# A change to a kernel

A Trainium2 kernel in Tile. Each change is traced through the code before it is run; then its result is given, and at the end why.

## The inputs

From the reference program:

~~~python
D_MODEL = 1024
BATCH = 1
SEQ = 512
DEPTH = 2
EXPAND = 2
D_INNER = EXPAND * D_MODEL
CHUNK = 128
NORM_EPS = 1e-6
S5_WIDTH = D_INNER // 2
S5_GROUP = 16
S5_GROUPS = S5_WIDTH // S5_GROUP
S5_STATE = 64
SSD_WIDTH = D_INNER - S5_WIDTH
SSD_HEAD_DIM = 64
SSD_HEADS = SSD_WIDTH // SSD_HEAD_DIM
SSD_GROUPS = 2
SSD_REP = SSD_HEADS // SSD_GROUPS
SSD_STATE = 128
SSD_CONV = 4
SSD_CONV_DIM = SSD_WIDTH + 2 * SSD_GROUPS * SSD_STATE
AB_PROJ = D_INNER + S5_WIDTH + SSD_CONV_DIM + SSD_HEADS
RET_HEADS = 4
RET_QK_DIM = D_MODEL // RET_HEADS
RET_V_DIM = D_INNER // RET_HEADS
RET_PROJ = 2 * RET_HEADS * RET_QK_DIM + 2 * D_INNER
ROPE_BASE = 10000.0
N_EVEN = (DEPTH + 1) // 2
N_ODD = DEPTH // 2
kernel_name = 's5_ssd_retention_hybrid'
F32 = jnp.float32
_first_inputs = setup_inputs
_narrow_inputs = setup_inputs
~~~

The reference program's inputs, by name, type and shape:

~~~text
x: float32 [1, 512, 1024]
layer_norm_w: float32 [2, 1024]
ab_w_in: float32 [1, 1024, 4624]
s5_lam_re: float32 [1, 64, 64]
s5_lam_im: float32 [1, 64, 64]
s5_log_dt: float32 [1, 64]
s5_b_re: float32 [1, 64, 64, 16]
s5_b_im: float32 [1, 64, 64, 16]
s5_c_re: float32 [1, 64, 16, 64]
s5_c_im: float32 [1, 64, 16, 64]
s5_d: float32 [1, 1024]
s5_glu_w: float32 [1, 1024, 1024]
s5_glu_b: float32 [1, 1024]
ssd_conv_w: float32 [1, 4, 1536]
ssd_conv_b: float32 [1, 1536]
ssd_dt_bias: float32 [1, 16]
ssd_a_log: float32 [1, 16]
ssd_d: float32 [1, 16]
ssd_norm_w: float32 [1, 1024]
ab_w_out: float32 [1, 2048, 1024]
ret_w_in: float32 [1, 1024, 6144]
ret_gn_w: float32 [1, 2048]
ret_gn_b: float32 [1, 2048]
ret_w_out: float32 [1, 2048, 1024]
final_norm_w: float32 [1024]
~~~

## The kernel

This version passes the check below. Parts that the changes do not touch are left out, as marked.

~~~python
import math
from contextlib import ExitStack, contextmanager
import numpy as np
import concourse.bass as bass
import concourse.tile as tile
from concourse import mybir
from concourse.masks import make_identity
from concourse._compat import with_exitstack
F32 = mybir.dt.float32
F32R = mybir.dt.float32r
I32 = mybir.dt.int32
AF = mybir.ActivationFunctionType
ALU = mybir.AluOpType
P = 128
SEQ = 512
D = 1024
KD = D // P
EPS = 1e-6
NC4 = SEQ // P
T5 = 8
NK = SEQ // T5
BUFS = {'x': 16, 'v': 17, 'm': 20, 's': 4, 'p': 5, 'f': 8}
POOL_P = ((1, 1), (2, 1), (3, 1))
WARM = 11
SILU_Z = (4, 1, 9, 10, 6, 11, 0, 15, 12, 14, 13, 5)
GELU_P = ()
AX, AZ = 200, 600
DEC_ACT = ()
SQ_POOL = 5
KEEP = (2, 3)
POOL_Z = (7,)
VEC_X = ((0, 0), (1, 0), (0, 1), (1, 1))
ORDER = """x10 b0 x8 x11 a0 x9 a1 x0 b1 x1 z9 x2 x3 z11 z2 a2 b2 x5 z8 x7 z10 x4 a3 x6 b3 s0 z0 c0 z14 s1
 c1 c2 z1 z3 z15 p0 z4 p1 s2 z12 p4 c3 z5 p2 z13 p6 s3 p3 p7 z6 p5 n0 z7 n1"""
MAGIC = 12582912.0
LOG2E = 1.4426950408889634
LN2_HI = 0.693359375
LN2_LO = -2.12194440e-4
TWO_PI_1 = 6.28125
TWO_PI_2 = 0.0019350051879882812
TWO_PI_3 = 2.0 * math.pi - 6.28125 - 0.0019350051879882812
@with_exitstack
def trunk_kernel(ctx: ExitStack, tc: tile.TileContext, a: dict, out: bass.AP):
    nc = tc.nc
    vec, act, pool, pe, sp = nc.vector, nc.scalar, nc.gpsimd, nc.tensor, nc.sync
    cp = ctx.enter_context(tc.tile_pool(name="cp", bufs=1))
    wq = ctx.enter_context(tc.tile_pool(name="wq", bufs=2))
    hp = ctx.enter_context(tc.tile_pool(name="hp", bufs=1))
    wp = ctx.enter_context(tc.tile_pool(name="wp", bufs=2))
    tp = ctx.enter_context(tc.tile_pool(name="tp", bufs=1))
    sv = ctx.enter_context(tc.tile_pool(name="sv", bufs=1))
    sm = ctx.enter_context(tc.tile_pool(name="sm", bufs=1))
    pp = ctx.enter_context(tc.tile_pool(name="pp", bufs=4, space=bass.MemoryType.PSUM))
    dp = ctx.enter_context(tc.tile_pool(name="dp", bufs=1, space=bass.MemoryType.DRAM))
    def acc(name):
        return pp.tile([P, 512], F32, name=name, tag="acc", bufs=3)
    def aux(name, tag="a"):
        return pp.tile([P, 512], F32, name=name, tag=tag, bufs=2 if tag == "a" else 3)
    def const(name, shape, src=None):
        t = cp.tile(shape, F32, name=name)
        if src is not None:
            sp.dma_start(t, src)
        return t
    wcount = [0]
    wdma = {}
    def after(name):
        return tc.issue_after(wdma[name])
    @contextmanager
    def rank(v):
        old = tc.cur_priority
        tc.cur_priority = v
        yield
        tc.cur_priority = old
    def rank_w():
        wcount[0] += 1
        return rank(-2000000 + 20 * wcount[0])
    def rank_e():
        return rank(-1000000 + 20 * wcount[0])
    def ld_w(src, name, halves=1, ahead=0):
        raw = wp.tile([P, KD, P], F32, name=name + "w", tag="raw", bufs=2)
        with rank(tc.cur_priority - ahead):
            wdma[name] = sp.dma_start(raw, src).ins
        return split_w(raw, name, halves)
    def split_w(raw, name, halves=1):
        h = wq.tile([P, KD, P], F32R, name=name + "h", tag="wh", bufs=2)
        lo = wq.tile([P, KD, P], F32R, name=name + "l", tag="wl", bufs=2)
        n = KD // halves
        with rank_w():
            for k in range(0, KD, n):
                act.activation(h[:, k:k + n], raw[:, k:k + n], AF.Copy)
                vec.tensor_tensor(lo[:, k:k + n], raw[:, k:k + n], h[:, k:k + n].bitcast(F32), op=ALU.subtract)
        return h, lo
    def mm3(ps, w, xh, xl, ks=range(KD), start=True, stop=True):
        wh, wl = w
        ks = list(ks)
        for i, k in enumerate(ks):
            pe.matmul(ps, wh[:, k, :], xh[k], start=start and i == 0, stop=False)
            pe.matmul(ps, wh[:, k, :], xl[k], start=False, stop=False)
            pe.matmul(ps, wl[:, k, :], xh[k], start=False, stop=stop and i == len(ks) - 1)
    def split(src, th, tl):
        act.activation(th, src, AF.Copy)
        vec.tensor_tensor(tl, src, th.bitcast(F32), op=ALU.subtract)
    lnw = const("lnw", [P, 2, KD])
    ident = cp.tile([P, P], F32, name="ident")
    make_identity(nc, ident)
    ones = cp.tile([P, 1], F32, name="ones")
    vec.memset(ones, 1.0)
    def rsqrt_col(parts, n, name):
        r = sm.tile([P, 8], F32, name=name, tag="rs_col", bufs=2)
# ... lines 110 to 114 left out
        vec.tensor_scalar(y.bitcast(I32), ms.bitcast(I32), 1, None, op0=ALU.logical_shift_right)
        vec.tensor_scalar(ms8, ms, -1.0 / 8192, None, op0=ALU.mult)
        vec.tensor_scalar(y.bitcast(I32), y.bitcast(I32), -1.0, 1597463007.0, op0=ALU.mult, op1=ALU.add)
        vec.scalar_tensor_tensor(t, y, y, ms, op0=ALU.mult, op1=ALU.mult)
        vec.scalar_tensor_tensor(u, t, -3.0, y, op0=ALU.add, op1=ALU.mult)
        vec.scalar_tensor_tensor(t, u, u, ms, op0=ALU.mult, op1=ALU.mult)
        vec.scalar_tensor_tensor(y, t, -12.0, u, op0=ALU.add, op1=ALU.mult)
        vec.scalar_tensor_tensor(t, y, y, ms8, op0=ALU.mult, op1=ALU.mult)
        vec.scalar_tensor_tensor(u, t, 768.0 / 8192, y, op0=ALU.add, op1=ALU.mult)
        return u
    def rsqrt_small(y, ss, n, name, w=4):
        ms = sm.tile([P, w], F32, name=name + "ms", tag="rs_ms", bufs=2, padded_shape=[P, 4])
        vec.tensor_scalar(ms, ss, 1.0 / n, EPS, op0=ALU.mult, op1=ALU.add)
        yi = sm.tile([P, w], I32, name=name + "yi", tag="rs_yi", bufs=2, padded_shape=[P, 4])
        vec.tensor_scalar(yi, ms.bitcast(I32), 1, None, op0=ALU.logical_shift_right)
        vec.tensor_scalar(yi, yi, -1.0, 1597463007.0, op0=ALU.mult, op1=ALU.add)
        cur = yi.bitcast(F32)
        for it in range(3):
            t = sm.tile([P, w], F32, name=f"{name}t{it}", tag="rs_t", bufs=2, padded_shape=[P, 4])
            vec.tensor_tensor(t, cur, cur, op=ALU.mult)
            vec.scalar_tensor_tensor(t, t, -0.5, ms, op0=ALU.mult, op1=ALU.mult)
            vec.scalar_tensor_tensor(y, t, 1.5, cur, op0=ALU.add, op1=ALU.mult)
            cur = y
    def rstd(sqs, n, name, bc):
        ps = aux(name + "ps")
        for c in range(NC4):
            for i, s in enumerate(sqs):
                pe.matmul(ps[:, c:c + 1], s[:, c * P:(c + 1) * P], ones,
                          start=i == 0, stop=i == len(sqs) - 1)
        y = sm.tile([P, 4], F32, name=name + "y", tag="rs_y", bufs=4)
        rsqrt_small(y, ps[:, 0:4], n, name)
        pb = aux(name + "pb")
        for c in range(NC4):
            pe.transpose(pb[:, c * P:(c + 1) * P], y[:, c:c + 1].broadcast_to([P, P]), ident)
        act.activation(bc, pb, AF.Copy)
        return y
    def t(tag, name, dt=F32, n=SEQ):
        return (hp if tag in ("x", "m") else tp).tile([P, n], dt, name=name, tag=tag, bufs=BUFS[tag], padded_shape=[P, SEQ + 4 if tag == "p" else SEQ])
    def f(name, shape, dt=F32):
        return tp.tile(shape, dt, name=name, tag="f", bufs=BUFS["f"])
    def big(name, shape):
        return tp.tile(shape, F32, name=name, tag="big", bufs=1)
    hT = []
    def layer0():
        xh, xl, sq = [], [], []
        def proj(src, name, tag="acc", ahead=0):
            ps = acc(name) if tag == "acc" else aux(name, tag)
            mm3(ps, ld_w(src, name, ahead=ahead), xh, xl)
            return ps
        xs = [t("v", f"x{k}") for k in range(KD)]
        warm = aux("warm", "b")
        with rank(-4000000):
            for i in range(WARM):
                pe.matmul(warm[:, 0:P], ones.broadcast_to([P, P]), ones.broadcast_to([P, P]), start=True, stop=True)
            act.activation(sv.tile([P, 1], F32, name="warm_act"), ones, AF.Copy)
        with rank(-3000000):
            sp.dma_start(xs[0], a["xT"][0])
            sp.dma_start(lnw, a["lnw"])
            raw = wp.tile([P, KD, P], F32, name="u0w", tag="raw", bufs=2)
            for h in range(2):
                sp.dma_start(raw[:, 4 * h:4 * h + 4], a["w_u"][0, :, 4 * h:4 * h + 4])
                for k in range(4 * h + 1, 4 * h + 4 + (h == 0)):
                    sp.dma_start(xs[k], a["xT"][k])
            w0 = split_w(raw, "u0", 2)
            raw = wp.tile([P, KD, P], F32, name="u1w", tag="raw", bufs=2)
            for h in range(2):
                sp.dma_start(raw[:, 4 * h:4 * h + 4], a["w_u"][1, :, 4 * h:4 * h + 4])
        with rank(-2500000):
            for k in range(KD):
                w = lnw[:, 0, k:k + 1]
                h, lo = t("x", f"xh{k}", F32R), t("x", f"xl{k}", F32R)
                act.activation(h, xs[k], AF.Identity, scale=w)
                vec.scalar_tensor_tensor(lo, xs[k], w, h.bitcast(F32), op0=ALU.mult, op1=ALU.subtract)
                xh.append(h), xl.append(lo)
        for k in range(KD):
            if k < SQ_POOL:
                pool.tensor_tensor(xs[k], xs[k], xs[k], op=ALU.mult)
            else:
                act.activation(xs[k], xs[k], AF.Square)
            if k:
                pool.tensor_tensor(xs[0], xs[0], xs[k], op=ALU.add)
        rbc = cp.tile([P, SEQ], F32, name="rbc0")
        with rank(-1400000):
            rstd(xs[:1], D, "rs0", rbc)
        u_d = dp.tile([T5, D, NK], F32, name="u_d")
        for m in range(8):
            if m == 2:
                s5 = s5_params()
            if m == 5:
                tri = const("tri", [P, P], a["tri"])
                hpar = const("hpar", [P, 2, 16], a["hpar"])
                cvw = const("cvw", [P, 12, 5], a["cvw"])
                chp = const("chp", [P, 4, KD], a["chp"])
            if m > 1:
                ps = proj(a["w_u"][m], f"u{m}", "b" if 3 <= m < 6 else "acc")
            else:
                ps = acc(f"u{m}")
                mm3(ps, split_w(raw, "u1", 2) if m else w0, xh, xl)
            with rank_e():
                us = t("p", f"us{m}")
                vec.tensor_tensor(us.rearrange("p (t k) -> p t k", t=T5),
                                  ps.rearrange("p (k t) -> p t k", t=T5),
                                  rbc.rearrange("p (k t) -> p t k", t=T5), op=ALU.mult)
                sp.dma_start(u_d[:, m * P:(m + 1) * P, :].rearrange("t c k -> c t k"),
                             us.rearrange("p (t k) -> p t k", t=T5))
        ps_dt = acc("dt")
        raw = wp.tile([P, KD, 64], F32, name="dtw", tag="raw", bufs=2, padded_shape=[P, KD, P])
        sp.dma_start(raw, a["w_dt"])
        wdt = wq.tile([P, KD, 64], F32R, name="dth", tag="wh", bufs=2, padded_shape=[P, KD, P])
        with rank_w():
            act.activation(wdt, raw, AF.Copy)
            vec.tensor_tensor(wdt[:, :, 32:48], raw[:, :, 0:16], wdt[:, :, 0:16].bitcast(F32), op=ALU.subtract)
        for k in range(KD):
            pe.matmul(ps_dt[0:64], wdt[:, k], xh[k], start=k == 0, stop=False)
            pe.matmul(ps_dt[0:64], wdt[:, k], xl[k], start=False, stop=k == KD - 1)
        sA = [P, NC4, 16]
        vT = t("s", "vT")[0:48]
        dtt = t("s", "dtt")[:, 0:384].rearrange("p (i c h) -> p i c h", i=6, c=NC4)
        with rank_e():
            vec.tensor_tensor(vT, ps_dt[0:48], rbc[0:48], op=ALU.mult)
        ps_v = aux("ps_v")
        for c in range(NC4):
            pe.transpose(ps_v[:, c * 48:(c + 1) * 48], vT[:, c * P:(c + 1) * P], ident[0:48, 0:48])
        v = dtt[:, 0]
        pv = ps_v[:, 0:192].rearrange("p (c i) -> p c i", c=NC4)
        vec.tensor_tensor(v, pv[:, :, 0:16], hpar[:, 0, :].unsqueeze(1).broadcast_to(sA), op=ALU.add)
        vec.tensor_tensor(v, v, pv[:, :, 32:48], op=ALU.add)
        e = dtt[:, 1]
        vec.scalar_tensor_tensor(e, v, -1.0, v, op0=ALU.mult, op1=ALU.max)
        act.activation(e, e, AF.Exp, scale=-1.0)
        ea = sv.tile([P, 16], F32, name="ea")
        act.activation(ea, hpar[:, 1, :], AF.Exp)
        s_ = dtt[:, 2]
        vec.tensor_scalar(s_, e, 2.0, None, op0=ALU.add)
        vec.reciprocal(s_, s_)
        vec.tensor_tensor(s_, s_, e, op=ALU.mult)
        z = dtt[:, 3]
        vec.tensor_tensor(z, s_, s_, op=ALU.mult)
# ... lines 253 to 256 left out
        vec.scalar_tensor_tensor(q, q, 1.0, s_, op0=ALU.add, op1=ALU.mult)
        vec.tensor_scalar(v, v, 0.0, None, op0=ALU.max)
        dtn = sv.tile(sA, F32, name="dtn")
        vec.scalar_tensor_tensor(dtn, q, 2.0, v, op0=ALU.mult, op1=ALU.add)
        da = dtt[:, 5]
        vec.scalar_tensor_tensor(da, dtn, -1.0, ea.unsqueeze(1).broadcast_to(sA), op0=ALU.mult, op1=ALU.mult)
        ps_a = aux("ps_a")
        pe.matmul(ps_a[:, 0:64], tri, da.rearrange("p c h -> p (c h)"), start=True, stop=True)
        pe.matmul(ps_a[:, 64:128], ones.broadcast_to([P, P]), da.rearrange("p c h -> p (c h)"), start=True, stop=True)
        nacs = sv.tile(sA, F32, name="nacs")
        vec.tensor_scalar(nacs.rearrange("p c h -> p (c h)"), ps_a[:, 0:64], -1.0, None, op0=ALU.mult)
        dcd = sv.tile([P, 2, NC4, 16], F32, name="dcd")
        ds, cd = dcd[:, 0], dcd[:, 1]
        vec.tensor_tensor(ds.rearrange("p c h -> p (c h)"), ps_a[:, 64:128], nacs.rearrange("p c h -> p (c h)"), op=ALU.add)
        vec.tensor_copy(cd.rearrange("p c h -> p (c h)"), ps_a[:, 64:128])
        dcf = dcd.rearrange("p i c h -> p (i c h)")
        act.activation(dcf, dcf, AF.Exp)
        ps_at = aux("ps_at")
        for c in range(NC4):
            pe.matmul(ps_at[0:16, c * P:(c + 1) * P], da[:, c, :], tri, start=True, stop=True)
        aT = t("s", "aT")[0:16].rearrange("p (c l) -> p c l", c=NC4)
        vec.tensor_copy(aT.rearrange("p c l -> p (c l)"), ps_at[0:16])
        at_d = dp.tile([NC4, 16, P], F32, name="at_d")
        sp.dma_start(at_d.rearrange("c h l -> h c l"), aT)
        s5_setup(s5)
        xbc = [None] * 12
        def conv(m):
            ps = proj(a["w_xbc"][m], f"xbc{m}", ahead=AX)
            with rank_e():
                pad = t("p", f"pad{m}", n=SEQ + 3)
                vec.memset(pad[:, 0:3], 0.0)
                vec.tensor_tensor(pad[:, 3:], ps, rbc, op=ALU.mult)
            g = t("v", f"cva{m}")
            act.activation(g, pad[:, 0:SEQ], AF.Identity, scale=cvw[:, m, 0:1], bias=cvw[:, m, 4:5])
            for j in range(1, 4):
                vec.scalar_tensor_tensor(g, pad[:, j:j + SEQ], cvw[:, m, j:j + 1], g,
                                         op0=ALU.mult, op1=ALU.add)
            act.activation(g, g, AF.Silu)
            xbc[m] = g
        y_d = s5["y_d"]
        prev = [None, None]
        ssdb = []
        def ssd(c):
            if c == 0:
                ssdb.append(big("ssdb", [P, 4, 8, P]))
            sb, yb, bT, cT = ssdb[0], xbc[0:8], xbc[8:10], xbc[10:12]
            cs = slice(c * P, (c + 1) * P)
            ps_cb = aux(f"cb{c}", "b")
            for gr in range(2):
                pe.matmul(ps_cb[:, gr * P:(gr + 1) * P], bT[gr][:, cs], cT[gr][:, cs], start=True, stop=True)
            cbn = t("s", f"cbn{c}").rearrange("p (i g l) -> p i g l", i=2, g=2)
            cbm, bn = cbn[:, 0], cbn[:, 1]
            vec.tensor_tensor(cbm, ps_cb[:, 0:256].rearrange("p (g l) -> p g l", g=2),
                              tri.unsqueeze(1).broadcast_to([P, 2, P]), op=ALU.mult)
            if c < NC4 - 1:
                ps_b = aux(f"pb{c}", "b")
                for gr in range(2):
                    pe.transpose(ps_b[:, gr * P:(gr + 1) * P], bT[gr][:, cs], ident)
                act.activation(bn.rearrange("p g l -> p (g l)"), ps_b[:, 0:256], AF.Copy)
            for gr in range(2):
                hs = slice(8 * gr, 8 * gr + 8)
                xdt = t("v", f"xdt{c}{gr}").rearrange("p (h d) -> p h d", d=64)
                ps_x = aux(f"px{c}{gr}", "b")
                for i in range(4):
                    pe.transpose(ps_x[:, i * P:(i + 1) * P], xbc[4 * gr + i][:, cs], ident)
                vec.tensor_tensor(xdt, ps_x.rearrange("p (h d) -> p h d", d=64),
                                  dtn[:, c, hs].unsqueeze(2).broadcast_to([P, 8, 64]), op=ALU.mult)
                abc = sb[:, 2 * gr]
                sp.dma_start(abc, at_d[c, hs, :].partition_broadcast(P))
                dec = sb[:, 2 * gr + 1]
                for i in range(8):
                    b_ = nacs[:, c, 8 * gr + i:8 * gr + i + 1]
                    if (c, gr) in DEC_ACT:
                        act.activation(dec[:, i, :], abc[:, i, :], AF.Abs, bias=b_)
                    else:
                        vec.tensor_scalar(dec[:, i, :], abc[:, i, :], b_, 0.0, op0=ALU.add, op1=ALU.min)
                act.activation(dec, dec, AF.Exp, scale=-1.0 if (c, gr) in DEC_ACT else 1.0)
                vec.tensor_tensor(dec, dec, cbm[:, gr, :].unsqueeze(1).broadcast_to([P, 8, P]), op=ALU.mult)
                if c < NC4 - 1:
                    xds = t("v", f"xds{c}{gr}")
                    pool.tensor_tensor(xds.rearrange("p (h d) -> p h d", d=64), xdt,
                                       ds[:, c, hs].unsqueeze(2).broadcast_to([P, 8, 64]), op=ALU.mult)
                    ps_s = aux(f"st{c}{gr}", "b")
                    pe.matmul(ps_s, bn[:, gr, :], xds, start=True, stop=True)
                if c > 0:
                    act.activation(abc, abc, AF.Exp)
                    pool.tensor_tensor(abc, abc, cT[gr][:, cs].unsqueeze(1).broadcast_to([P, 8, P]), op=ALU.mult)
                ps_y = aux(f"y{c}{gr}", "b")
                for pr in range(4):
                    for hh in range(2):
                        i = 2 * pr + hh
                        o = ps_y[64 * hh:64 * hh + 64, pr * P:(pr + 1) * P]
                        pe.matmul(o, xdt[:, i, :], dec[:, i, :], start=True, stop=c == 0)
                        if c > 0:
                            pe.matmul(o, prev[gr][:, 64 * i:64 * i + 64], abc[:, i, :], start=False, stop=True)
                for pr in range(4):
                    m = 4 * gr + pr
                    vec.scalar_tensor_tensor(yb[m][:, cs], xbc[m][:, cs], chp[:, 0, m:m + 1],
                                             ps_y[:, pr * P:(pr + 1) * P], op0=ALU.mult, op1=ALU.add)
                if c == 0:
                    prev[gr] = t("s", f"prev{gr}")
                    act.activation(prev[gr], ps_s, AF.Copy)
                elif c < NC4 - 1:
                    h_ = prev[gr].rearrange("p (h d) -> p h d", d=64)
                    vec.tensor_tensor(h_, h_, cd[:, c, hs].unsqueeze(2).broadcast_to([P, 8, 64]), op=ALU.mult)
                    vec.tensor_tensor(prev[gr], prev[gr], ps_s, op=ALU.add)
        z_d = dp.tile([16, P, SEQ], F32, name="z_d")
        def gate_in(m):
            ps = proj(a["w_za" if m >= 8 else "w_zb"][m % 8], f"z{m}", ahead=AZ)
            with rank_e():
                zt = t("p", f"z{m}s")
                vec.tensor_tensor(zt, ps, rbc, op=ALU.mult)
                if m in SILU_Z:
                    act.activation(zt, zt, AF.Silu)
                sp.dma_start(z_d[m], zt)
        y5h, y5l, za = [None] * 8, [None] * 8, [None] * 8
        ybh, ybl = [None] * 8, [None] * 8
        def glu_in(m):
            if za[m - m % 2] is None:
                zp = f(f"za{m}r", [P, 2, SEQ])
                za[m - m % 2:m - m % 2 + 2] = [zp[:, 0], zp[:, 1]]
            zt = za[m]
            sp.dma_start(zt, z_d[8 + m])
            y = s5["y"].get(m)
            if y is None:
                y = t("m", f"y5{m}r")
                sp.dma_start(y, y_d[m])
            h, lo = t("m", f"y5h{m}", F32R), t("m", f"y5l{m}", F32R)
            if 8 + m not in SILU_Z:
                act.activation(zt, zt, AF.Silu)
            if m // 2 in GELU_P:
                act.activation(y, y, AF.Gelu_apprx_tanh)
            (pool if m in POOL_Z else vec).tensor_tensor(zt, zt, y, op=ALU.mult)
            split(y, h, lo)
            y5h[m], y5l[m] = h, lo
        def ssd_norm(gr):
            yb = xbc[0:8]
            sqs = []
            for i in range(4):
                m = 4 * gr + i
                zt = t("p", f"zb{m}r")
                sp.dma_start(zt, z_d[m])
                if m not in SILU_Z:
                    act.activation(zt, zt, AF.Silu)
                pool.tensor_tensor(yb[m], yb[m], zt, op=ALU.mult)
                act.activation(zt, yb[m], AF.Square)
                if i:
                    pool.tensor_tensor(sqs[0], sqs[0], zt, op=ALU.add)
                sqs.append(zt)
            rg = t("m", f"rg{gr}")
            rstd(sqs[:1], 512, f"rsg{gr}", rg)
            for i in range(4):
                m = 4 * gr + i
                vec.scalar_tensor_tensor(yb[m], yb[m], chp[:, 1, m:m + 1], rg, op0=ALU.mult, op1=ALU.mult)
                h, lo = t("v", f"ybh{m}", F32R), t("s" if m == 7 else "v", f"ybl{m}", F32R)
                split(yb[m], h, lo)
                ybh[m], ybl[m] = h, lo
        stage = dict(a=lambda j: s5_state(s5, u_d, j), b=lambda j: s5_kern(s5, j), c=lambda j: s5_out(s5, j),
                     s=ssd, x=conv, z=gate_in, p=glu_in, n=ssd_norm)
        for o in ORDER.split():
            stage[o[0]](int(o[1:]))
        yb = xbc[0:8]
        yah, yal = [], []
        for m in range(8):
            ps = acc(f"gl{m}")
            mm3(ps, ld_w(a["w_glu"][m], f"gl{m}"), y5h, y5l)
            with rank_e():
                sg = t("p", f"sg{m}")
                act.activation(sg, ps, AF.Sigmoid, bias=chp[:, 3, m:m + 1])
                vec.tensor_tensor(sg, sg, za[m], op=ALU.mult)
                h, lo = t("x", f"yah{m}", F32R), t("x", f"yal{m}", F32R)
                split(sg, h, lo)
            yah.append(h), yal.append(lo)
        for m in range(KD):
            ps = acc(f"ob{m}")
            mm3(ps, ld_w(a["w_o0"][m, 1], f"ob{m}"), ybh, ybl)
            with rank_e():
                if m % 2 == 0:
                    xp = f(f"h{m}", [P, 2, SEQ])
                x = xp[:, m % 2]
                with after(f"ob{m}"):
                    sp.dma_start(x, a["xT"][m])
                vec.tensor_tensor(x, ps, x, op=ALU.add)
                hT.append(x)
        for m in range(KD):
            ps = acc(f"oa{m}")
            mm3(ps, ld_w(a["w_o0"][m, 0], f"oa{m}"), yah, yal)
            with rank_e():
                vec.tensor_tensor(hT[m], hT[m], ps, op=ALU.add)
    def cmul(eng, o, x, y, shape, name, conj_tmp):
        (orr, oi), (xr, xi), (yr, yi) = o, x, y
        t1, t2 = conj_tmp
        eng.tensor_tensor(t1, xr, yr, op=ALU.mult)
        eng.tensor_tensor(t2, xi, yi, op=ALU.mult)
        eng.tensor_tensor(orr, t1, t2, op=ALU.subtract)
        eng.tensor_tensor(t1, xr, yi, op=ALU.mult)
        eng.tensor_tensor(t2, xi, yr, op=ALU.mult)
        eng.tensor_tensor(oi, t1, t2, op=ALU.add)
    def s5_params():
        W = 64
        cnt = [0]
        scr = [t("m", f"s5scr{i}").rearrange("p (i w) -> p i w", w=W) for i in range(3)]
        scr2 = t("m", "s5scr3").rearrange("p (i w) -> p i w", w=2 * W)
        def s():
            cnt[0] += 1
            return scr[(cnt[0] - 1) // 8][:, (cnt[0] - 1) % 8]
        pr = t("m", "s5p", n=3 * W).rearrange("p (i w) -> p i w", w=W)
        sp.dma_start(pr, a["s5p"])
        def exp_parts(x):
            xc = s()
            vec.tensor_scalar(xc, x, -87.0, 88.0, op0=ALU.max, op1=ALU.min)
            n = s()
            vec.tensor_scalar(n, xc, LOG2E, MAGIC, op0=ALU.mult, op1=ALU.add)
            vec.tensor_scalar(n, n, MAGIC, None, op0=ALU.subtract)
            vec.scalar_tensor_tensor(xc, n, -LN2_HI, xc, op0=ALU.mult, op1=ALU.add)
            vec.scalar_tensor_tensor(xc, n, -LN2_LO, xc, op0=ALU.mult, op1=ALU.add)
            em = s()
            vec.tensor_scalar(em, xc, 1.0 / 362880, None, op0=ALU.mult)
            for c in (40320, 5040, 720, 120, 24, 6, 2):
                vec.scalar_tensor_tensor(em, em, 1.0 / c, xc, op0=ALU.add, op1=ALU.mult)
            vec.scalar_tensor_tensor(em, em, 1.0, xc, op0=ALU.add, op1=ALU.mult)
            sf = s()
            vec.tensor_scalar(sf.bitcast(I32), n, 127.0, 8388608.0, op0=ALU.add, op1=ALU.mult)
            vec.tensor_tensor(em, em, sf, op=ALU.mult)
            return sf, em
        sf, em = exp_parts(pr[:, 2, :])
        dt = s()
        vec.tensor_tensor(dt, em, sf, op=ALU.add)
        lr = s()
        vec.tensor_scalar(lr, pr[:, 0, :], -1e-4, None, op0=ALU.min)
        li = pr[:, 1, :]
        xa = s()
        vec.tensor_tensor(xa, lr, dt, op=ALU.mult)
        sf, em = exp_parts(xa)
        mag = s()
        vec.tensor_tensor(mag, em, sf, op=ALU.add)
# ... lines 493 to 495 left out
        vec.tensor_tensor(th, li, dt, op=ALU.mult)
        n = s()
        vec.tensor_scalar(n, th, 0.5 / math.pi, MAGIC, op0=ALU.mult, op1=ALU.add)
        vec.tensor_scalar(n, n, MAGIC, None, op0=ALU.subtract)
        for cst in (TWO_PI_1, TWO_PI_2, TWO_PI_3):
            vec.scalar_tensor_tensor(th, n, -cst, th, op0=ALU.mult, op1=ALU.add)
# ... lines 502 to 506 left out
        vec.tensor_tensor(zz, hh, hh, op=ALU.mult)
        qq = scr2[:, 2]
        vec.tensor_scalar(qq, zz, 1.0 / math.factorial(13), None, op0=ALU.mult)
        for k in (11, 9, 7, 5, 3):
            sg = 1.0 if (k // 2) % 2 == 0 else -1.0
            vec.scalar_tensor_tensor(qq, qq, sg / math.factorial(k), zz, op0=ALU.add, op1=ALU.mult)
        vec.scalar_tensor_tensor(qq, qq, 1.0, hh, op0=ALU.add, op1=ALU.mult)
# ... lines 514 to 520 left out
        vec.tensor_tensor(nr, cm_, mag, op=ALU.mult)
        vec.tensor_tensor(nr, nr, em1, op=ALU.add)
        vec.tensor_scalar(pw[:, 0, 0, :], nr, 1.0, None, op0=ALU.add)
        den, t1, t2 = s(), s(), s()
        vec.tensor_tensor(den, lr, lr, op=ALU.mult)
        vec.tensor_tensor(t1, li, li, op=ALU.mult)
        vec.tensor_tensor(den, den, t1, op=ALU.add)
# ... lines 528 to 531 left out
        vec.tensor_tensor(t1, nr, lr, op=ALU.mult)
        vec.tensor_tensor(t2, ai, li, op=ALU.mult)
        vec.tensor_tensor(t1, t1, t2, op=ALU.subtract)
        vec.tensor_tensor(cf[:, 0, :], t1, den, op=ALU.mult)
        vec.tensor_tensor(t1, ai, lr, op=ALU.mult)
        vec.tensor_tensor(t2, nr, li, op=ALU.mult)
        vec.tensor_tensor(t1, t1, t2, op=ALU.add)
# ... lines 539 to 541 left out
        for n_ in (1, 2, 4):
            base = pw[:, n_ - 1, :, :]
            sh_ = [P, n_, W]
            cmul(vec, (pw[:, n_:2 * n_, 0, :], pw[:, n_:2 * n_, 1, :]),
                 (pw[:, 0:n_, 0, :], pw[:, 0:n_, 1, :]),
                 (base[:, 0, :].unsqueeze(1).broadcast_to(sh_), base[:, 1, :].unsqueeze(1).broadcast_to(sh_)),
                 sh_, "pw", (cm1[:, 0:n_, :], cm2[:, 0:n_, :]))
        al = f("s5al", [P, 8, 2, 32])
        sb = [P, 8, 32]
        cmul(vec, (al[:, :, 0, :], al[:, :, 1, :]),
             (pw[:, :, 0, 32:64], pw[:, :, 1, 32:64]),
             (cf[:, 0, 32:64].unsqueeze(1).broadcast_to(sb), cf[:, 1, 32:64].unsqueeze(1).broadcast_to(sb)),
             sb, "al", (cm1[:, :, 0:32], cm2[:, :, 0:32]))
        pws = sv.tile([P, 2, 8, 2, 32], F32, name="s5pws")
        pool.memset(pws[:, :, 0, 0, :], 1.0)
        pool.memset(pws[:, :, 0, 1, :], 0.0)
        for par in range(2):
            q = slice(64 * par, 64 * par + 64)
            act.activation(pws[0:64, par, 1:8], pw[q, 0:7, :, 0:32], AF.Copy)
            for c in range(2):
                act.activation(pws[64:128, par, 1:8, c], pw[q, 0:7, c, 0:32], AF.Copy, scale=1.0 - 2.0 * c)
        al_d = dp.tile([8, 2, 64, 2, 32], F32, name="al_d")
        for h in range(2):
            sp.dma_start(al_d[:, :, :, h].rearrange("k c x f -> x (k c) f"),
                         al[64 * h:64 * h + 64].rearrange("p k c f -> p (k c) f"))
        m8 = sv.tile([P, 32], F32, name="s5m8")
# ... lines 568 to 570 left out
        rot = big("rot", [P, 2, 32, NK])
        pool.memset(rot[:, 0, :, 0:1], 1.0)
        pool.memset(rot[:, 1, :, 0:1], 0.0)
        h32 = [P, 32]
        scr4 = scr4[:, 0:192].rearrange("p (i w) -> p i w", w=32)
# ... lines 576 to 578 left out
        def square():
            vec.tensor_tensor(w1, ca, ca, op=ALU.mult)
            vec.tensor_tensor(w2, sa, sa, op=ALU.mult)
            vec.scalar_tensor_tensor(sb_, ca, 2.0, sa, op0=ALU.mult, op1=ALU.mult)
            vec.tensor_tensor(cb_, w1, w2, op=ALU.subtract)
            vec.tensor_tensor(w1, cb_, cb_, op=ALU.mult)
            vec.tensor_tensor(w2, sb_, sb_, op=ALU.mult)
            vec.tensor_tensor(w1, w1, w2, op=ALU.add)
            vec.tensor_scalar(w1, w1, -0.5, 1.5, op0=ALU.mult, op1=ALU.add)
            vec.tensor_tensor(ca, cb_, w1, op=ALU.mult)
            vec.tensor_tensor(sa, sb_, w1, op=ALU.mult)
# ... lines 590 to 594 left out
        while n < NK:
# ... lines 596 to 598 left out
            for k0 in range(0, n, 16):
                nn = min(16, n - k0)
                sh = [P, 32, nn]
                cc, cs_ = (lv[:, i].unsqueeze(2).broadcast_to(sh) for i in range(2))
                xr, xi = (rot[:, i, :, k0:k0 + nn] for i in range(2))
                yr, yi = (rot[:, i, :, n + k0:n + k0 + nn] for i in range(2))
                cmul(pool, (yr, yi), (xr, xi), (cc, cs_), sh, "rot", (rt[:, 0, :, 0:nn], rt[:, 1, :, 0:nn]))
            n *= 2
            if n < NK:
                square()
        return dict(pws=pws, al_d=al_d, cf=cf, m8=m8, rot=rot)
    def s5_setup(s5):
        kd = dp.tile([4, P, 2, 256], F32, name="kd")
        zt = f("s5z", [P, 2, P])
        pool.memset(zt, 0.0)
        for j in range(4):
            sp.dma_start(kd[j, :, :, 0:P], zt)
        cf = s5["cf"]
        sH = [P, 16, 16]
        bAh, bd = [], []
        for ci in range(2):
            x = t("m", f"s5bA{ci}").rearrange("p (g c) -> p g c", c=16)
            sp.dma_start(x, a["s5bA"][:, ci])
            bAh.append(x)
        cm = t("m", "s5cm").rearrange("p (i g c) -> p i g c", i=2, c=16)
        for gh in range(2):
            gl = slice(16 * gh, 16 * gh + 16)
            c0 = cf[:, 0, gl].unsqueeze(2).broadcast_to(sH)
            c1 = cf[:, 1, gl].unsqueeze(2).broadcast_to(sH)
            d = [t("m", f"s5bd{gh}{par}").rearrange("p (g c) -> p g c", c=32) for par in range(2)]
            for par in range(2):
                pool.memset(d[par][:, :, 16 - 16 * par:32 - 16 * par], 0.0)
            for ci in range(2):
                pool.tensor_tensor(cm[:, 0], c0, bAh[ci][:, gl], op=ALU.mult)
                pool.tensor_tensor(cm[:, 1], c1, bAh[1 - ci][:, gl], op=ALU.mult)
                for par in range(2):
                    q = slice(64 * par, 64 * par + 64)
                    pool.tensor_tensor(d[par][64 * ci:64 * ci + 64, :, 16 * par:16 * par + 16], cm[q, ci], cm[q, 1 - ci],
                                       op=ALU.subtract if ci else ALU.add)
            bd.append(d)
        y_d = dp.tile([8, P, SEQ], F32, name="y_d")
        o_d = dp.tile([4, 4, P, SEQ], F32, name="o_d")
        eye, dK = const("eye", [P, 16], a["eye"]), const("dK", [P, 8], a["dK"])
        s5.update(eye=eye, dK=dK, kd=kd, bd=bd, y_d=y_d, o_d=o_d, X={}, U={}, y={})
    def s5_state(s5, u_d, j):
        rot = s5["rot"]
        U = f(f"U{j}", [P, 16, NK])
        for tt in range(T5):
            sp.dma_start(U[16 * tt:16 * tt + 16],
                         u_d[tt, 256 * j:256 * j + 256, :].rearrange("(g c) k -> c g k", c=16))
        pss = [aux(f"S{j}{c}") for c in range(2)]
        for par in range(2):
            g0 = 16 * j + 8 * par
            al, b, tm = (f(f"{n}{j}{par}", [P, 2, 8, 2, 32]) for n in ("al", "b", "tm"))
            for tt in range(T5):
                src = s5["al_d"][T5 - 1 - tt, :, g0:g0 + 8].rearrange("c g h f -> c (g h f)")
                sp.dma_start(al[16 * tt:16 * tt + 16].rearrange("p c g h f -> p c (g h f)"),
                             src.partition_broadcast(16))
            sp.dma_start(b, a["s5bP"][j, par])
            eng = pool if (j, par) in POOL_P else vec
            for c in range(2):
                eng.tensor_tensor(tm[:, c], al[:, c], b[:, c], op=ALU.mult)
            eng.tensor_tensor(tm[:, 0], tm[:, 0], tm[:, 1], op=ALU.add)
            for c in range(2):
                eng.tensor_tensor(al[:, c], al[:, c], b[:, 1 - c], op=ALU.mult)
            eng.tensor_tensor(al[:, 1], al[:, 1], al[:, 0], op=ALU.subtract)
            for c, Pt in enumerate((tm[:, 0], al[:, 1])):
                for i in range(8):
                    pe.matmul(pss[c][64 * par:64 * par + 64, i * NK:(i + 1) * NK],
                              Pt[:, i].rearrange("p h f -> p (h f)"), U[:, 8 * par + i, :],
                              start=True, stop=True)
        g8 = slice(8 * j, 8 * j + 8)
        mg = t("m", f"mg{j}").rearrange("p (g k) -> p g k", k=NK)
        act.activation(mg, s5["m8"][:, g8].unsqueeze(2).broadcast_to([P, 8, NK]), AF.Copy)
        vec.memset(mg[:, :, 0:1], 0.0)
        gi, gt = ([t("m", f"{n}{j}{c}").rearrange("p (g k) -> p g k", k=NK) for c in range(2)]
                  for n in ("gi", "X"))
        for c in range(2):
            sc = pss[c].rearrange("p (g k) -> p g k", k=NK)[:, :, 0:NK - 1]
            vec.memset(gi[c][:, :, 0:1], 0.0)
            vec.tensor_tensor(gi[c][:, :, 1:], sc, rot[:, 0, g8, 1:], op=ALU.mult)
            vec.tensor_tensor(gt[1 - c][:, :, 1:], sc, rot[:, 1, g8, 1:], op=ALU.mult)
        for c, op in enumerate((ALU.add, ALU.subtract)):
            vec.tensor_tensor(gi[c][:, :, 1:], gi[c][:, :, 1:], gt[c][:, :, 1:], op=op)
        for c in range(2):
# ... lines 684 to 689 left out
        X = (gt[0], mg)
        for par, c in ((0, 0), (1, 0), (0, 1), (1, 1)):
            q = slice(64 * par, 64 * par + 64)
            eng = vec if (par, c) in VEC_X else pool
            eng.tensor_tensor(X[par][64 * c:64 * c + 64], gt[c][q], gi[c][q], op=ALU.add if c else ALU.subtract)
        s5["X"][j], s5["U"][j] = X, U
    def s5_kern(s5, j):
        pws, kd, bd = (s5[k] for k in ("pws", "kd", "bd"))
        sh = [P, 4, T5, 16]
        ps_k = aux(f"K{j}")
        o_d = s5["o_d"]
        ct = t("m", f"ct{j}").rearrange("p (i r g c) -> p i r g c", i=2, r=2, c=16)
        sp.dma_start(ct, a["s5c"][j])
        for hf in range(2):
            gs = slice(8 * j + 4 * hf, 8 * j + 4 * hf + 4)
            os = []
            for par in range(2):
                o, tm = t("m", f"O{j}{hf}{par}"), t("m", f"ot{j}{hf}{par}")
                for c, x in enumerate((o, tm)):
                    pool.tensor_tensor(x.rearrange("p (g k c) -> p g k c", g=4, c=16),
                                       ct[:, c, par, 4 * hf:4 * hf + 4].unsqueeze(2).broadcast_to(sh),
                                       pws[:, par, :, c, gs].rearrange("p k g -> p g k").unsqueeze(3).broadcast_to(sh),
# ... lines 712 to 726 left out
    def s5_out(s5, j):
        kd, y_d, X, U = s5["kd"], s5["y_d"], s5["X"][j], s5["U"][j]
        O = []
# ... lines 730 to 767 left out
    def layer1():
        gnp = const("gnp", [P, 2, 16], a["gnp"])
        tab = big("tab", [P, 8, SEQ])
        cosT, sinT, rbc = tab[:, 0], tab[:, 1], tab[:, 6]
# ... lines 772 to 774 left out
        hh, hl, sq = [], [], []
# ... lines 776 to 785 left out
        rnat = cp.tile([P, 4], F32, name="rnat")
        y_ = rstd(sq[:1], D, "rs1", rbc)
        vec.tensor_copy(rnat, y_)
        vec.tensor_tensor(cosT, cosT, rbc, op=ALU.mult)
        vec.tensor_tensor(sinT, sinT, rbc, op=ALU.mult)
        def proj(src, name, tag="acc"):
            ps = acc(name) if tag == "acc" else aux(name, tag)
            mm3(ps, ld_w(src, name), hh, hl)
            return ps
        def rot(h, which):
# ... lines 796 to 807 left out
            return r
        def mmx(ps, x, y, xs, ys, start, stop):
            if ys.stop - ys.start > P:
                prs = ((x[0], y[0]), (x[0], y[1]), (x[1], y[0]))
            else:
                prs = ((x[2], y[2]),)
            for i, (p, q) in enumerate(prs):
                pe.matmul(ps, p[:, xs], q[:, ys], start=start and i == 0, stop=stop and i == len(prs) - 1)
        def qkv(h):
# ... lines 817 to 830 left out
            for c in range(NC4):
                x = t("v", f"v{h}{c}s")
                mu = sm.tile([P, 1], F32, name=f"mu{h}{c}", tag="mu", bufs=4)
# ... lines 834 to 916 left out
        ss = sv.tile([P, NC4, 4], F32, name="ss")
        def fold(c, i, ps, cols, part):
            x = fin[c][i][:, cols]
            vec.tensor_tensor(x, x, ps, op=ALU.add)
            sq = t("p", f"fq{c}{part}")
            act.activation(sq[:, cols], x, AF.Square, accum_out=ss[:, c, part:part + 1])
# ... lines 923 to 937 left out
        for kq in range(4):
            raw = wp.tile([P, 2, 512], F32, name=f"om{kq}w", tag="raw", bufs=2)
# ... lines 940 to 963 left out
def _tiles(w, kt, mt):
    k, m = w.shape
    return np.ascontiguousarray(w.reshape(kt, P, mt, P).transpose(2, 1, 0, 3))
def _layout(i):
# ... lines 968 to 974 left out
    r["w_u"] = _tiles(w[:, 2048:3072], KD, 8)
# ... lines 976 to 998 left out
    r["eye"] = np.tile(np.eye(16, dtype=np.float32), (8, 1))
# ... lines 1000 to 1015 left out
    dec = np.stack([np.where(dd >= 0, (1.0 - 2.0 ** (-5.0 - h)) ** np.maximum(dd, 0) / 16.0, 0.0)
                          for h in range(4)])
    r["tab"] = np.concatenate([np.cos(th)[None], np.sin(th)[None], dec]).transpose(1, 0, 2)
    return {k: np.ascontiguousarray(v, dtype=np.float32) for k, v in r.items()}
def _build(arrays):
    import concourse.bacc as bacc
    nc = bacc.Bacc("TRN2", target_bir_lowering=False, num_devices=1)
    aps = {k: nc.dram_tensor(f"in_{k}_dram", v.shape, F32, kind="ExternalInput").ap() for k, v in arrays.items()}
    out = nc.dram_tensor("out_0_dram", (SEQ, D), F32, kind="ExternalOutput").ap()
    with tile.TileContext(nc, schedule_with_timeline_sim=True) as tc:
        trunk_kernel(tc, aps, out)
    return nc
def kernel(**inputs):
    from concourse.bass_utils import run_bass_kernel_spmd
    arrays = _layout(inputs)
    nc = _build(arrays)
    r = run_bass_kernel_spmd(nc, [{f"in_{k}_dram": v for k, v in arrays.items()}], core_ids=[0])
    return r.results[0]["out_0_dram"].reshape(1, SEQ, D)
~~~

## The check

Each version is built for the chip and then run in the instruction-level simulator with its race detector on. The run must end, and the outputs must be finite and agree with the reference within bounds. A version can fail by a data race, a semaphore race, a deadlock, NaN or inf, wrong values, a read of memory that it has not written, or a refusal by the build. The simulator fills memory that was never written with NaN and refuses most reads of bytes that still belong to an earlier tile. Tile gives a tile its slot at its first write; tiles of one tag take their slots in the order in which the code first writes them, while other ready work may be reordered; a deadlock over slots is found when the kernel is built.

## Change 1, to the kernel above

~~~diff
--- before.py
+++ after.py
@@ -25,8 +25,6 @@
 SILU_Z = (4, 1, 9, 10, 6, 11, 0, 15, 12, 14, 13, 5)
 GELU_P = ()
 AX, AZ = 200, 600
-DEC_ACT = ()
-SQ_POOL = 5
 KEEP = (2, 3)
 POOL_Z = (7,)
 VEC_X = ((0, 0), (1, 0), (0, 1), (1, 1))
@@ -167,39 +165,42 @@
             for i in range(WARM):
                 pe.matmul(warm[:, 0:P], ones.broadcast_to([P, P]), ones.broadcast_to([P, P]), start=True, stop=True)
             act.activation(sv.tile([P, 1], F32, name="warm_act"), ones, AF.Copy)
+        rbc = cp.tile([P, SEQ], F32, name="rbc0")
         with rank(-3000000):
-            sp.dma_start(xs[0], a["xT"][0])
-            sp.dma_start(lnw, a["lnw"])
-            raw = wp.tile([P, KD, P], F32, name="u0w", tag="raw", bufs=2)
-            for h in range(2):
-                sp.dma_start(raw[:, 4 * h:4 * h + 4], a["w_u"][0, :, 4 * h:4 * h + 4])
-                for k in range(4 * h + 1, 4 * h + 4 + (h == 0)):
-                    sp.dma_start(xs[k], a["xT"][k])
-            w0 = split_w(raw, "u0", 2)
-            raw = wp.tile([P, KD, P], F32, name="u1w", tag="raw", bufs=2)
-            for h in range(2):
-                sp.dma_start(raw[:, 4 * h:4 * h + 4], a["w_u"][1, :, 4 * h:4 * h + 4])
-        with rank(-2500000):
             for k in range(KD):
-                w = lnw[:, 0, k:k + 1]
+                sp.dma_start(xs[k], a["xT"][k])
+                if k == 0:
+                    sp.dma_start(lnw, a["lnw"])
+            s5pr = t("m", "s5p", n=192).rearrange("p (i w) -> p i w", w=64)
+            sp.dma_start(s5pr, a["s5p"])
+            w01 = []
+            for i in range(2):
+                raw = wp.tile([P, KD, P], F32, name=f"u{i}w", tag="raw", bufs=2)
+                sp.dma_start(raw, a["w_u"][i])
+                w01.append(raw)
+            pss = aux("rs0ps")
+            for k in range(KD):
+                sq = t("m", f"xq{k}")
+                act.activation(sq, xs[k], AF.Square)
+                for c in range(NC4):
+                    pe.matmul(pss[:, c * KD + k:c * KD + k + 1], sq[:, c * P:(c + 1) * P], ones, start=True, stop=True)
+            sm0 = sm.tile([P, 4], F32, name="rs0s", tag="rs_ms", bufs=2)
+            vec.tensor_reduce(sm0, pss[:, 0:NC4 * KD].rearrange("p (c k) -> p c k", k=KD), mybir.AxisListType.X, ALU.add)
+            y0 = sm.tile([P, 4], F32, name="rs0y", tag="rs_y", bufs=4)
+            rsqrt_small(y0, sm0, D, "rs0")
+            pb0 = aux("rs0pb")
+            for c in range(NC4):
+                pe.transpose(pb0[:, c * P:(c + 1) * P], y0[:, c:c + 1].broadcast_to([P, P]), ident)
+            act.activation(rbc, pb0, AF.Copy)
+            for k in range(KD):
+                vec.scalar_tensor_tensor(xs[k], xs[k], lnw[:, 0, k:k + 1], rbc, op0=ALU.mult, op1=ALU.mult)
                 h, lo = t("x", f"xh{k}", F32R), t("x", f"xl{k}", F32R)
-                act.activation(h, xs[k], AF.Identity, scale=w)
-                vec.scalar_tensor_tensor(lo, xs[k], w, h.bitcast(F32), op0=ALU.mult, op1=ALU.subtract)
+                split(xs[k], h, lo)
                 xh.append(h), xl.append(lo)
-        for k in range(KD):
-            if k < SQ_POOL:
-                pool.tensor_tensor(xs[k], xs[k], xs[k], op=ALU.mult)
-            else:
-                act.activation(xs[k], xs[k], AF.Square)
-            if k:
-                pool.tensor_tensor(xs[0], xs[0], xs[k], op=ALU.add)
-        rbc = cp.tile([P, SEQ], F32, name="rbc0")
-        with rank(-1400000):
-            rstd(xs[:1], D, "rs0", rbc)
         u_d = dp.tile([T5, D, NK], F32, name="u_d")
         for m in range(8):
-            if m == 2:
-                s5 = s5_params()
+            if m == 0:
+                s5 = s5_params(s5pr)
             if m == 5:
                 tri = const("tri", [P, P], a["tri"])
                 hpar = const("hpar", [P, 2, 16], a["hpar"])
@@ -209,12 +210,11 @@
                 ps = proj(a["w_u"][m], f"u{m}", "b" if 3 <= m < 6 else "acc")
             else:
                 ps = acc(f"u{m}")
-                mm3(ps, split_w(raw, "u1", 2) if m else w0, xh, xl)
+                mm3(ps, split_w(w01[m], f"u{m}"), xh, xl)
             with rank_e():
                 us = t("p", f"us{m}")
-                vec.tensor_tensor(us.rearrange("p (t k) -> p t k", t=T5),
-                                  ps.rearrange("p (k t) -> p t k", t=T5),
-                                  rbc.rearrange("p (k t) -> p t k", t=T5), op=ALU.mult)
+                act.activation(us.rearrange("p (t k) -> p t k", t=T5),
+                               ps.rearrange("p (k t) -> p t k", t=T5), AF.Copy)
                 sp.dma_start(u_d[:, m * P:(m + 1) * P, :].rearrange("t c k -> c t k"),
                              us.rearrange("p (t k) -> p t k", t=T5))
         ps_dt = acc("dt")
@@ -231,7 +231,7 @@
         vT = t("s", "vT")[0:48]
         dtt = t("s", "dtt")[:, 0:384].rearrange("p (i c h) -> p i c h", i=6, c=NC4)
         with rank_e():
-            vec.tensor_tensor(vT, ps_dt[0:48], rbc[0:48], op=ALU.mult)
+            act.activation(vT, ps_dt[0:48], AF.Copy)
         ps_v = aux("ps_v")
         for c in range(NC4):
             pe.transpose(ps_v[:, c * 48:(c + 1) * 48], vT[:, c * P:(c + 1) * P], ident[0:48, 0:48])
@@ -282,15 +282,13 @@
         xbc = [None] * 12
         def conv(m):
             ps = proj(a["w_xbc"][m], f"xbc{m}", ahead=AX)
+            g = t("v", f"cva{m}")
             with rank_e():
-                pad = t("p", f"pad{m}", n=SEQ + 3)
-                vec.memset(pad[:, 0:3], 0.0)
-                vec.tensor_tensor(pad[:, 3:], ps, rbc, op=ALU.mult)
-            g = t("v", f"cva{m}")
-            act.activation(g, pad[:, 0:SEQ], AF.Identity, scale=cvw[:, m, 0:1], bias=cvw[:, m, 4:5])
-            for j in range(1, 4):
-                vec.scalar_tensor_tensor(g, pad[:, j:j + SEQ], cvw[:, m, j:j + 1], g,
-                                         op0=ALU.mult, op1=ALU.add)
+                act.activation(g, ps, AF.Identity, scale=cvw[:, m, 3:4], bias=cvw[:, m, 4:5])
+                for j in range(2, -1, -1):
+                    d = 3 - j
+                    vec.scalar_tensor_tensor(g[:, d:], ps[:, 0:SEQ - d], cvw[:, m, j:j + 1], g[:, d:],
+                                             op0=ALU.mult, op1=ALU.add)
             act.activation(g, g, AF.Silu)
             xbc[m] = g
         y_d = s5["y_d"]
@@ -325,13 +323,9 @@
                 sp.dma_start(abc, at_d[c, hs, :].partition_broadcast(P))
                 dec = sb[:, 2 * gr + 1]
                 for i in range(8):
-                    b_ = nacs[:, c, 8 * gr + i:8 * gr + i + 1]
-                    if (c, gr) in DEC_ACT:
-                        act.activation(dec[:, i, :], abc[:, i, :], AF.Abs, bias=b_)
-                    else:
-                        vec.tensor_scalar(dec[:, i, :], abc[:, i, :], b_, 0.0, op0=ALU.add, op1=ALU.min)
-                act.activation(dec, dec, AF.Exp, scale=-1.0 if (c, gr) in DEC_ACT else 1.0)
-                vec.tensor_tensor(dec, dec, cbm[:, gr, :].unsqueeze(1).broadcast_to([P, 8, P]), op=ALU.mult)
+                    act.activation(dec[:, i, :], abc[:, i, :], AF.Exp, bias=nacs[:, c, 8 * gr + i:8 * gr + i + 1])
+                vec.scalar_tensor_tensor(dec, dec, 1.0, cbm[:, gr, :].unsqueeze(1).broadcast_to([P, 8, P]),
+                                         op0=ALU.min, op1=ALU.mult)
                 if c < NC4 - 1:
                     xds = t("v", f"xds{c}{gr}")
                     pool.tensor_tensor(xds.rearrange("p (h d) -> p h d", d=64), xdt,
@@ -365,9 +359,7 @@
             ps = proj(a["w_za" if m >= 8 else "w_zb"][m % 8], f"z{m}", ahead=AZ)
             with rank_e():
                 zt = t("p", f"z{m}s")
-                vec.tensor_tensor(zt, ps, rbc, op=ALU.mult)
-                if m in SILU_Z:
-                    act.activation(zt, zt, AF.Silu)
+                act.activation(zt, ps, AF.Silu if m in SILU_Z else AF.Copy)
                 sp.dma_start(z_d[m], zt)
         y5h, y5l, za = [None] * 8, [None] * 8, [None] * 8
         ybh, ybl = [None] * 8, [None] * 8
@@ -452,7 +444,7 @@
         eng.tensor_tensor(t1, xr, yi, op=ALU.mult)
         eng.tensor_tensor(t2, xi, yr, op=ALU.mult)
         eng.tensor_tensor(oi, t1, t2, op=ALU.add)
-    def s5_params():
+    def s5_params(pr):
         W = 64
         cnt = [0]
         scr = [t("m", f"s5scr{i}").rearrange("p (i w) -> p i w", w=W) for i in range(3)]
@@ -460,8 +452,6 @@
         def s():
             cnt[0] += 1
             return scr[(cnt[0] - 1) // 8][:, (cnt[0] - 1) % 8]
-        pr = t("m", "s5p", n=3 * W).rearrange("p (i w) -> p i w", w=W)
-        sp.dma_start(pr, a["s5p"])
         def exp_parts(x):
             xc = s()
             vec.tensor_scalar(xc, x, -87.0, 88.0, op0=ALU.max, op1=ALU.min)
~~~

### Trace

1. Hunks in order.
 - Constants `DEC_ACT` and `SQ_POOL` go.
 - Head of layer0: `rbc` is allocated earlier; all `xs` are loaded, then `s5pr` (tag m) and two `raw` tiles. `xq0..7` (tag m) feed `pss` (tag a), which is reduced to `sm0` (tag rs_ms), `y0` (rs_y), `pb0` (tag a) and `rbc`. `xs` is then scaled in place and split.
 - `s5_params(s5pr)` moves to m == 0. u0 and u1 are split inside the m loop. `us` and `vT` become ACT copies from PSUM.
 - conv reads `ps` directly with shifts, without `pad`. dec uses Exp with a bias, then min with 1. gate_in applies Silu or Copy from PSUM.

2. Is a removed name still read? The printed uses of `DEC_ACT` (ssd) and `SQ_POOL` (the square loop) are both deleted by the diff. Lines 772 to 774 and 776 to 785 of layer1 are left out, so nothing is claimed about them. `w0` is replaced by `w01[m]`, and m is 0 or 1 in that branch. The deleted `with rank(-2500000)` owned `w = lnw[...]`, which had no other printed reader.

3. Normalisation, by numbers. For k = 0, `sq` is [128, 512]; four matmuls write columns c*8, giving 0, 8, 16, 24. For k = 7 the columns are 7, 15, 23, 31. Thus columns 0..31 are all written before `pss[:, 0:NC4 * KD]` is read as (c k), and the X reduction gives [128, 4], the shape of `sm0`. Does `start=True` in one bank destroy earlier columns? The Trainium skill's PSUM page says `first_mm` clears bits, not data, and each column is a single-matmul group, so the 31 others keep their values. The reduction has one PSUM input, which VectorE may read.

4. `rsqrt_small(y0, sm0, D, "rs0")` computes ms = sum/1024 + EPS. Tag rs_ms has two slots: `sm0` takes one and `rs0ms` the other, both of 16 bytes, so neither waits for itself. `y0` is written three times by the iteration before the transposes read it. The names `rs0ps` and `rs0pb` each occur once, since the `rstd` call with "rs0" is removed. `pss` and `pb0` fill the two tag-a banks and have no cyclic need: `pss` ends at the reduction.

5. Are the scaled values right? `xs[k]` becomes x * lnw * rbc. `lnw` is loaded by the DMA after `xs[0]`; its reader gets a dependency from Tile. Squares are taken into `xq`, not in place, so raw x survives until the scaling, which Tile orders after the Square. The projections are linear, so removing the later `rbc` factor must occur everywhere: us, vT, conv and gate_in all drop it. Printed layer0 has no other `rbc` reader. layer1 has its own `rbc = tab[:, 6]`. Consistent.

6. Slots of tag m (20). First writes follow code order: `s5p`, `xq0..7`, then `s5scr` and later scratch. `xq` tiles are freed by matmuls that need only `ones` and `pss`, so a successor can always get one. `s5p` is held until s5_params has read it, and s5_params waits on nothing from the projections. The DMA that writes `s5pr` precedes every reader.

7. Tag raw (2): `u0w` and `u1w` fill both slots, and `u2w` needs the u0 split. `split_w(w01[0], "u0")` is coded before `ld_w` of u2, and u1 before u3. Tags wh and wl have two slots each with u0 and u1 first. No cycle appears.

8. conv. The first instruction sets g = 1*ps*w3 + bias over all 512 columns, so g is fully written. For j = 2, d = 1: g[1:512] += ps[0:511]*w2. For j = 0, d = 3: g[3:512] += ps[0:509]*w0. The old form had pad[t + j] = x[t + j - 3], the same taps, with zeros to the left now omitted. Output and in1 are the same address range, so there is no shifted overlap. ACT and VectorE read one bank, which could collide; but each `scalar_tensor_tensor` also reads the g that ACT wrote, so the semaphore on g separates them.

9. Could holding `ps` until g has a tag-v slot block the acc tag? There are 17 v slots. The eight `xs` tiles are freed by the splits. The 12 `cva` tiles follow, and in ORDER all twelve x stages precede s0, the first xdt user. The twelve fit without any later release.

10. `us`: the ACT Copy takes ps as (k t) rearranged to p t k, reading fp32 PSUM and writing SBUF with both shapes [P, 8, 64]. That is legal for ScalarE, and each column is written once. `vT` copies 48 of the 64 partitions written by the dt matmuls.

11. dec. Old: exp(min(abc + b, 0)) * cbm. New: min(exp(abc + b), 1) * cbm. Exp is monotonic, so the two agree in exact arithmetic. abc must be the raw cumulative sum while the Exp reads it: `act.activation(abc, abc, AF.Exp)` comes later in code for c > 0, and Tile keeps that write after the reads. Is the `scalar_tensor_tensor` in place on dec legal? Same address in and out, with the broadcast cbm from SBUF: yes.

12. Can the Exp overflow? For l < s, abc + b = acs[l] - acs[s] is positive, and it grows with up to 127 steps of dtn * ea. Above about 88 the result is +Inf. The old line clamped first. Then min(Inf, 1) = 1, and the masked cbm entry is 0 by `tri`, giving 0 and no NaN. So the values stay right; the open matter is whether an Inf in `dec` occurs and is flagged on the way. The magnitudes of dt bias and A are in the inputs, which are not printed, so this stays possible rather than shown.

13. gate_in: Silu or Copy straight from ps into `zt`, then DMA. glu_in and ssd_norm apply Silu only to those not in SILU_Z, so each z gets it once.

14. Weighing. Wiring, slots and taps close. The riskiest new access is the Exp of an unclamped difference in dec; its `op0=ALU.min` with 1.0 and the zero in `cbm` close it for values, leaving an Inf on the way as the one remaining way to fail (E). The forecast is a pass, with that reservation.

Verdict before the run: it passes the check (chance of passing: 66 in 100).

### Result

The version produced NaN or inf.

~~~text
NonfiniteError: dt.float32@ssdb_2116_set:[[4096, 128], [1, 128]]_acted has 3278 nonfinite elements, 20.00732421875%
~~~

## Trying a fix

Step 12 left this open. The message shows it: `ssdb` has rows of 4096 elements, and the activation's [128, 128] output is one `dec[:, i, :]`, with 3278 of 16384 elements nonfinite. The argument must be clamped before `AF.Exp`; `op0=ALU.min` acts afterwards.

~~~diff
--- before.py
+++ after.py
@@ -324,7 +324,8 @@
                 dec = sb[:, 2 * gr + 1]
                 for i in range(8):
-                    act.activation(dec[:, i, :], abc[:, i, :], AF.Exp, bias=nacs[:, c, 8 * gr + i:8 * gr + i + 1])
-                vec.scalar_tensor_tensor(dec, dec, 1.0, cbm[:, gr, :].unsqueeze(1).broadcast_to([P, 8, P]),
-                                         op0=ALU.min, op1=ALU.mult)
+                    vec.tensor_scalar(dec[:, i, :], abc[:, i, :], nacs[:, c, 8 * gr + i:8 * gr + i + 1], 0.0,
+                                      op0=ALU.add, op1=ALU.min)
+                act.activation(dec, dec, AF.Exp)
+                vec.tensor_tensor(dec, dec, cbm[:, gr, :].unsqueeze(1).broadcast_to([P, 8, P]), op=ALU.mult)
                 if c < NC4 - 1:
                     xds = t("v", f"xds{c}{gr}")
~~~

Every argument of the Exp is now at most 0, so each result lies between 0 and 1, and the product with `cbm` is finite. The eight clamps cover all of `dec` before the Exp reads it, and no tile or slot is added. What remains is a fault later in the run that the early stop hid, such as a value error in the folded `rbc` or the shifted taps; steps 5 and 8 support both. Chance of passing: 88 in 100.

The patched version passed the check.

The run confirms that a clamp ahead of the Exp is enough for the check; the patched version was not run on a chip. The patch cures the fault, since no positive argument reaches the Exp that writes `dec`. It gives up this part of the change: the Exp with its bias on ScalarE and the fused min and multiply, taking back the eight VectorE clamps per group. The other hunks passed together, none tested alone.

## Why change 1 failed

An exponential has to be bounded at its argument, over every element that it writes, masked ones included. The rule comes from the fp32 range, whose exp overflows above about 88.7, and from the check, which inspects what an activation such as this Exp writes. Before the change, `op1=ALU.min` with 0.0 kept every argument at or below 0.

On a chip, not run, min(Inf, 1) is 1 and times 0 is 0, so by the code's arithmetic only the checker objects.

The trace in hindsight. Step 12 reached the cause and left it open: "So the values stay right; the open matter is whether an Inf in `dec` occurs and is flagged on the way." Step 14 forecast a pass on the strength of a `min` that protects the consumer's result, not the tile that Exp has already written. The check listed NaN or inf as a failure apart from wrong values.

The magnitudes are not printed, but the diff showed the signal: both forms that it removed, the clamp and the `AF.Abs` with a negative scale, kept Exp's argument at or below 0 across the masked triangle. With up to 127 steps, an average `dtn * ea` of about 0.7 already passes 88.7.

Step 11's "the two agree in exact arithmetic" settles nothing about fp32 range.

To carry over. When a change moves a clamp from before an exponential to after it, bound the exponential's argument over every element, masked ones included, since this check rejects an Inf in an intermediate tile even if the next instruction removes it.
